# A change to a kernel

A Trainium2 kernel in Tile. Each change is traced through the code before it is run; then its result is given, and at the end why.

## The inputs

From the reference program:

~~~python
D_MODEL = 1024
BATCH = 1
SEQ = 512
DEPTH = 1
GDN_HEADS = 4
GDN_HEAD_DIM = 128
GDN_WIDTH = GDN_HEADS * GDN_HEAD_DIM
GDN_CONV = 4
GDN_CHUNK = 64
S5_GROUP = 16
S5_GROUPS = 32
S5_WIDTH = S5_GROUPS * S5_GROUP
S5_STATE = 64
DIFF_HEADS = 4
DIFF_HEAD_DIM = 64
DIFF_V_DIM = 2 * DIFF_HEAD_DIM
DIFF_WIDTH = DIFF_HEADS * DIFF_V_DIM
Q_BLOCK = 128
MIX_WIDTH = GDN_WIDTH + S5_WIDTH + DIFF_WIDTH
IN_SIZES = (GDN_WIDTH, GDN_WIDTH, GDN_WIDTH, GDN_WIDTH, GDN_HEADS, GDN_HEADS,
            S5_WIDTH,
            DIFF_HEADS * 2 * DIFF_HEAD_DIM, DIFF_HEADS * 2 * DIFF_HEAD_DIM, DIFF_WIDTH)
IN_WIDTH = sum(IN_SIZES)
D_FF = 2816
FFN_CONV = 3
EPS = 1e-6
_first_inputs = first_inputs
_narrow_inputs = first_inputs
DEPTH_2 = 2
D_MIX = 1024
MLA_HEADS = 6
MLA_Q_RANK = 256
MLA_KV_RANK = 128
MLA_NOPE = 64
MLA_ROPE = 32
MLA_V = 64
ROPE_THETA = 10000.0
POOL_WINDOWS = (2, 4, 8, 16)
POOL_GROUP = 64
POOL_WIDTH = POOL_GROUP * len(POOL_WINDOWS)
FOX_HEADS = 6
BLOCK_Q = 128
def setup_inputs(seed=0):
    out = dict(first_inputs(seed))
    for name, value in second_inputs(seed + 1).items():
        if name != "x":
            out[name + "_2"] = value
    return out
def setup_inputs(seed=0):
    import zlib
    import numpy as np
    out = dict(_drawn_inputs(seed))
    spreads = {}
    factors = {'ffn1_norm_2': 8.0,
     'ffn1_w_gu_2': 8.0,
     'ffn1_w_down_2': 8.0,
     'mix_norm_2': 8.0,
     'w_in_2': 8.0,
     'q_a_norm_2': 64.0,
     'w_q_b_2': 8.0,
     'kv_a_norm_2': 64.0,
     'w_kv_b_2': 8.0,
     'pool_w_2': 8.0,
     'pool_scale_2': 8.0,
     'fox_b_f_2': 200.0,
     'w_out_2': 8.0,
     'ffn2_norm_2': 21.374,
     'ffn2_w_gu_2': 8.0,
     'ffn2_w_down_2': 8.0,
     'final_norm_2': 22.764}
    for name, (base, spread) in spreads.items():
        noise = np.random.default_rng([zlib.crc32(name.encode()), seed]).standard_normal(out[name].shape)
        drawn = base * np.exp(spread * noise) if base else spread * noise
        out[name] = __import__('jax').numpy.asarray(drawn.astype(out[name].dtype))
    for name, factor in factors.items():
        out[name] = (out[name] * factor).astype(out[name].dtype)
    return out
~~~

## The kernel

This version passes the check below. Parts that the changes do not touch are left out, as marked.

~~~python
import math
from contextlib import ExitStack
import numpy as np
import concourse.bass as bass
import concourse.tile as tile
from concourse import mybir
F32 = mybir.dt.float32
F32R = mybir.dt.float32r
AF = mybir.ActivationFunctionType
ALU = mybir.AluOpType
PSUM = bass.MemoryType.PSUM
S = 512
D = 1024
# ... lines 14 to 16 left out
EPS = 1e-6
# ... lines 18 to 30 left out
        self.parts, self.at, self.n = [], {}, 0
    def add(self, name, a):
        a = np.asarray(a, np.float32)
        self.at[name] = (self.n, a.shape[1])
# ... lines 35 to 37 left out
        return np.ascontiguousarray(np.concatenate(self.parts, axis=1))
def by_feature(v):
    return v.reshape(-1, 128).T
def constants():
# ... lines 42 to 53 left out
    same = (i[:, None] // 64) == (i[None, :] // 64)
# ... lines 55 to 91 left out
    for q in range(4):
        rows = slice(64 * (q % 2), 64 * (q % 2) + 64)
# ... lines 94 to 105 left out
def lay_out(inputs):
    I = {k: np.asarray(v) for k, v in inputs.items()}
    A = {}
# ... lines 109 to 188 left out
    rows = lambda v: np.broadcast_to(v.reshape(1, -1), (128, v.size))
# ... lines 190 to 205 left out
    s.add("ldt", rows(I["s5_log_dt"][0]))
# ... lines 207 to 212 left out
class Slots:
    def __init__(self, n):
        self.n = n
# ... lines 216 to 221 stand in the diff
        self.xp = pool("xp", 1)
        self.xgp = pool("xgp", 1)
        self.wraw = pool("wraw", 3)
        self.whl = pool("whl", 2)
# ... lines 226 to 230 left out
        self.xT = [self.x_slot("xT", k) for k in range(KD)]
    def scope(self, es, name, bufs, **k):
        return es.enter_context(self.tc.tile_pool(name=name, bufs=bufs, reuse_waits="tile", **k))
    def psum(self, es, pp, ps, po):
        self.pp = self.scope(es, "pp", pp, space=PSUM)
        self.pm = self.scope(es, "pm", ps, space=PSUM)
        self.pa = self.scope(es, "pa", po, space=PSUM) if po else None
    def x_slot(self, name, k):
        return self.xp.tile([128, S], F32, name=f"{name}{k}", tag=f"xT{k}")
    def consts(self, pool, key, eng=None, tag=None):
        n = self.at[key].n
        t = pool.tile([128, n], F32, name=key, tag=tag or key)
        (eng or self.nc.gpsimd).dma_start(out=t, in_=self.A[key])
        return {k: t[:, o:o + w] for k, (o, w) in self.at[key].at.items()}
    def ps(self):
        return self.pm.tile([128, S], F32, name="ps", tag="ps")
# ... lines 247 to 253 stand in the diff
        kw = {} if op1 is None else dict(op1=op1)
        (eng or self.nc.vector).tensor_scalar(out=out, in0=a, scalar1=s1, scalar2=s2, op0=op0, **kw)
# ... lines 256 to 259 left out
    def split_of(self, pool, src, name, scale=None, bufs=None):
        h = pool.tile([128, S], F32R, name=name + "h", tag=name + "h", bufs=bufs)
        l = pool.tile([128, S], F32R, name=name + "l", tag=name + "l", bufs=bufs)
        self.split_into(h, l, src, scale)
        return h, l
    def split_into(self, h, l, src, scale=None):
        if scale is None:
            self.act(h, src, AF.Copy)
            self.tt(l, src, h.bitcast(F32), ALU.subtract)
        else:
            self.act(h, src, AF.Copy, scale=scale)
            self.stt(l, src, scale, h.bitcast(F32), ALU.mult, ALU.subtract)
    def weights(self, src, kt):
        n = kt * 128
        with self.tc.high_priority(130):
            raw = self.wraw.tile([128, 8 * 128], F32, name="wr", tag="wr")
            self.nc.sync.dma_start(out=raw[:, :n], in_=src.rearrange("p k n -> p (k n)"))
            h = self.whl.tile([128, 8 * 128], F32R, name="wh", tag="wh")
            l = self.whl.tile([128, 8 * 128], F32R, name="wl", tag="wl")
# ... lines 279 to 286 stand in the diff
            h, l = ready or self.weights(src[:, k0:k0 + step, :], step)
# ... lines 288 to 315 stand in the diff
            try:
                next(gen)
            except StopIteration as e:
                return e.value
    def take(self, slots, n=1):
        yield lambda: slots.n >= n
        slots.n -= n
    def rstd(self, *a, **k):
# ... lines 324 to 330 stand in the diff
            self.ts(v, s, scale, ALU.mult, eps, ALU.add)
# ... lines 332 to 339 stand in the diff
        out = (pool or self.bc).tile([128, S], F32, name=tag, tag=tag)
        self.nc.scalar.copy(out=out, in_=p)
        yield 0.25, 0.7
        return out
    def c4(self, tag, shape=(128, 4), dt=F32):
        return self.cs.tile(list(shape), dt, name=tag, tag=tag)
    def squares(self, tiles, eng=None):
        acc = None
        for t in tiles:
            t, scale = t if isinstance(t, tuple) else (t, 1.0)
            sq = self.tmp.tile([128, S], F32, name="sq", tag="sq")
            self.act(sq, t, AF.Square, scale=scale)
            if acc is None:
                acc = sq
            else:
                new = self.tmp.tile([128, S], F32, name="acc", tag="acc")
                self.tt(new, acc, sq, ALU.add, eng=eng or self.nc.gpsimd)
                acc = new
        return acc
# ... lines 359 to 365 stand in the diff
    def rsqrt(self, v):
        M = ALU.mult
        g, r, t = self.c4("cg", dt=mybir.dt.int32), self.c4("cr"), self.c4("ct")
        self.ts(g, v.bitcast(mybir.dt.int32), -0.5, M, 1597463007.0, ALU.add)
        cur = g.bitcast(F32)
        for _ in range(3):
            self.tt(t, cur, cur, M)
            self.stt(t, t, -0.5, v, M, M)
# ... lines 374 to 388 stand in the diff
            h = self.xgp.tile([128, S], F32R, name=f"xgh{k}", tag=f"xgh{k}")
            l = self.xgp.tile([128, S], F32R, name=f"xgl{k}", tag=f"xgl{k}")
            self.split_into(h, l, self.xT[k], gain[:, k:k + 1])
            xs.append((h, l))
        return xs
    def add_product(self, src, xs, scale=None):
        self.at_once(self.add_steps(src, xs, scale))
    def add_steps(self, src, xs, scale=None):
        for o in range(KD):
            p = self.product(src[o], xs)
            if scale is None:
                self.tt(self.xT[o], p, self.xT[o], ALU.add)
            else:
                self.stt(self.xT[o], p, scale, self.xT[o], ALU.mult, ALU.add)
            yield 0.65 * len(xs), 0
# ... lines 404 to 410 stand in the diff
        self.ident = self.consts(self.const, "cst_i", self.nc.scalar)["ident"]
        self.col = self.consts(self.const, "cols", self.nc.scalar)
        self.added, self.stages, self.ready = set(), 0, {}
# ... lines 414 to 419 left out
    def ffn(self, name, gain, scale=None, conv=False, before=None, last=False):
        A, nc = self.A, self.nc
        with ExitStack() as es:
            self.psum(es, 5, 3, 0)
            gp, fp = self.scope(es, "gp", 14), self.scope(es, "fp", 2)
            if before is not None:
# ... lines 426 to 428 left out
            xs, r = self.gained(gain), None
# ... lines 430 to 432 left out
            for half in range(2):
                gs = []
                for _ in range(HALF[half]):
# ... lines 436 to 451 left out
                    gs.append(self.split_of(gp, g, "gs"))
                    i += 1
                if last and half == 1:
                    self.finish(self.add_steps(A[f"{name}_d{half}"], gs, scale), fp)
                else:
                    self.add_product(A[f"{name}_d{half}"], gs, scale)
    def two_norms(self, gain):
        M = ALU.mult
        p, v = self.ps(), self.c4("cv")
        s = self.sums(p, self.squares(self.xT))
        acc2 = self.squares([(t, gain[:, k:k + 1]) for k, t in enumerate(self.xT)], eng=self.nc.vector)
        self.ts(v, s, 1.0 / D, M, EPS, ALU.add)
        r1 = self.c4("r1")
        self.nc.vector.tensor_copy(out=r1, in_=self.rsqrt(v))
        p, v = self.ps(), self.c4("cv")
        self.stt(v, self.sums(p, acc2), 1.0 / D, r1, M, M)
        self.tt(v, v, r1, M)
        self.ts(v, v, EPS, ALU.add)
        r2 = self.rsqrt(v)
# ... lines 471 to 478 stand in the diff
            self.stt(self.xT[k], self.xT[k], gain[:, k:k + 1], out[1], M, M)
        return out[0]
# ... lines 481 to 487 stand in the diff
            if k < KD - 1:
                if acc is not None:
                    new = self.tmp.tile([128, S], F32, name="acc", tag="acc")
# ... lines 491 to 504 stand in the diff
            if n % 2:
                self.act(ot[:, n], ot[:, n], AF.Copy, scale=r[:, n:n + 1])
            else:
                self.ts(ot[:, n], ot[:, n], r[:, n:n + 1], M)
            (nc.sync, nc.scalar)[n % 2].dma_start(out=self.out[0, n * 128:n * 128 + 128, :], in_=ot[:, n])
# ... lines 510 to 528 left out
    def attend(self, ap, small, room, heads, scale, po):
        late = None
        for qb in (3, 2, 1, 0):
            yield from self.take(room[qb])
            n = (qb + 1) * 128
            es = []
            for qT, kT, _, _ in heads:
                p = self.ps()
                self.mm(p[:, :n], qT[:, qb * 128:n], kT[:, :n])
# ... lines 538 to 541 left out
                es.append(e)
            pe = 0.43 * (qb + 1)
# ... lines 544 to 576 stand in the diff
            od, os5, og = [], [], []
            self.gate_done, self.n_e = False, 2
            with ExitStack() as es:
# ... lines 580 to 586 left out
                for k in range(KD):
                    self.nc.sync.dma_start(out=away[k], in_=self.xT[k])
# ... lines 589 to 594 left out
            self.xT = [self.x_slot("xT", k) for k in range(KD)]
            for k in range(KD):
                self.nc.sync.dma_start(out=self.xT[k], in_=away[k])
            with ExitStack() as es:
                self.psum(es, 2, 6, 0)
                gf, gp = (self.scope(es, n, 2) for n in ("gdf", "gdp"))
                K = self.consts(self.scope(es, "gdc", 1), "cst_m", self.nc.sync)
# ... lines 602 to 605 left out
    def first_load(self, sp):
# ... lines 607 to 616 left out
        self.hl = self.const.tile([128, 128], F32R, name="hl")
        nc.gpsimd.tensor_copy(out=self.hl, in_=zero)
        blocks = []
        for n in range(4):
            src = self.A["x"][n * 128:n * 128 + 128]
            if n < 2:
                t = [self.op.tile([128, S], F32R, name=f"x{c}", tag=f"g{c}").bitcast(F32) for c in "hl"]
                for i in range(2):
                    nc.sync.dma_start(out=t[i], in_=src[:, i * S:i * S + S])
            else:
                w = self.wraw.tile([128, D], F32, name="wr", tag="wr")
                nc.sync.dma_start(out=w, in_=src)
                t = [w[:, :S], w[:, S:]]
            blocks.append(t)
        ps = [self.pp.tile([128, S], F32, name="pp", tag="pp") for _ in range(2)]
        ps += [f() for f in (self.ps, self.ps, self.ps, self.po, self.po, self.po)]
        v2, v = self.c4("v2", (128, 4, 2)), self.c4("cv")
        self.xs = [tuple(self.xgp.tile([128, S], F32R, name=f"xg{c}{k}", tag=f"xg{c}{k}") for c in "hl")
                   for k in range(KD)]
        at = lambda half, k, n=0, w=256: ps[4 * half + k // 2][:, 256 * (k % 2) + 128 * n:][:, :w]
        cs = [slice(256 * half, 256 * half + 256) for half in range(2)]
        for half, c in enumerate(cs):
# ... lines 639 to 645 stand in the diff
                self.stt(l[:, c], at(half, k), g, h[:, c].bitcast(F32), ALU.mult, ALU.subtract)
        self.ready[12] = self.weights(self.A["w_in"][12], KD)
        for half, c in enumerate(cs):
            for k in range(KD):
                if k % 2:
                    nc.scalar.copy(out=self.xT[k][:, c], in_=at(half, k))
                else:
                    nc.vector.tensor_copy(out=self.xT[k][:, c], in_=at(half, k))
        for n in range(4):
            for i in range(2):
                sq = self.tmp.tile([128, S], F32, name="acc", tag="acc")
# ... lines 657 to 664 stand in the diff
        yield lambda: all(k in dict(o) for o in outs for k in keys)
        todo = [dict(o)[k] for o in outs for k in keys]
        steps = self.add_steps(self.A[w], todo)
        for o in range(KD):
            if pace:
                yield lambda: self.stages >= pace + o
            yield next(steps)
        self.added.add(w)
    def proj(self, unit):
        return self.product(self.A["w_in"][unit], self.xs, self.ready.pop(unit, None))
    def scaled(self, pool, p, tag, bufs=None):
        t = pool.tile([128, S], F32, name=tag, tag=tag, bufs=bufs)
        self.tt(t, p, self.r, ALU.mult)
        return t
    def diff_lambda(self, small):
# ... lines 680 to 682 left out
        for n, (a, b) in enumerate((("q1", "k1"), ("q2", "k2"))):
# ... lines 684 to 689 left out
    def diff(self, dp, small, lane, nlam, outs):
# ... lines 691 to 693 left out
        for h in (lane, lane + 2):
            slot = lambda name, k: self.x_slot(name, 4 * lane + k)
            ts = []
# ... lines 697 to 703 stand in the diff
            nc.scalar.copy(out=vt, in_=pv.rearrange("p (n v) -> p n v", n=4))
# ... lines 705 to 707 left out
            for qb in range(4):
                n = (qb + 1) * 128
                es = []
                for c in range(2):
                    rows = slice(64 * c, 64 * c + 64)
                    p = self.ps()
                    self.mm(p[:, :n], qT[rows, qb * 128:n], kT[rows, :n])
                    es.append(self.softmax(dp, small, p, n, 0.125))
                rs = small.tile([128, 1], F32, name="rs", tag="rs")
                nc.vector.reciprocal(out=rs, in_=es[1][1])
                self.stt(rs, rs, nlam, es[0][1], ALU.mult, ALU.mult)
# ... lines 719 to 725 stand in the diff
            rr = yield from self.rstd_steps([oT], 1.0 / 128, eps, keep=False)
            self.stt(oT, oT, gain, rr, ALU.mult, ALU.mult)
            outs.append((h, self.split_of(self.op, oT, "g")))
# ... lines 729 to 735 left out
    def exp_exact(self, pool, x, shape, tag):
# ... lines 737 to 739 left out
        M, A = ALU.mult, ALU.add
# ... lines 741 to 757 left out
    def s5_tables(self, sp, pr):
        nc = self.nc
        M = ALU.mult
        K = self.consts(sp, "cst_s", nc.sync)
# ... lines 762 to 834 left out
    def s5(self, sp, sq, tables, outs):
# ... lines 836 to 839 left out
        for i in range(4):
            uts.append(self.scaled(sp, self.proj(12 + i), f"su{i}"))
            yield 5.2, 0
        pool = nc.gpsimd
        for i in range(4):
            uT = uts[i]
            G = slice(8 * i, 8 * i + 8)
            sh4 = [128, 8, 8, 16]
            pw = lambda t, j0: t[:, j0:j0 + 8, G].rearrange("p j g -> p g j").unsqueeze(3).to_broadcast(sh4)
            mt = lambda t: t[:, G, :].unsqueeze(2).to_broadcast(sh4)
# ... lines 850 to 856 left out
            WB = cmul("WB", 0, B1, B2, nc.vector)
# ... lines 858 to 864 stand in the diff
                for jj in range(4):
                    self.mm(p[:, jj * 128:jj * 128 + 128], WJ[:, 4 * q + jj, :, :].rearrange("p g h -> p (g h)"),
                            C1[:, G, :])
# ... lines 868 to 890 stand in the diff
            shc = [128, 8, 64]
            ca = sq.tile([128, 512], F32, name="ca", tag="ca")
            v8 = lambda t: t.rearrange("p (g c) -> p g c", g=8)
            self.tt(v8(ca), th8[:, 0, G].unsqueeze(2).to_broadcast(shc),
                    K["chunk"].unsqueeze(1).to_broadcast(shc), M)
            self.reduced(sq, ca, [128, 512], "ca")
            sn, cs = self.sincos(sq, ca, [128, 512], "ca")
# ... lines 898 to 904 stand in the diff
            lo, hi = slice(0, 64), slice(64, 128)
# ... lines 906 to 916 left out
            m63 = lambda t, rows: v8(t)[rows, :, 0:63]
# ... lines 918 to 924 left out
            u3 = uT.rearrange("p (c j) -> p c j", j=8)
# ... lines 926 to 939 stand in the diff
                    self.mm(yv[rows, :, j], yt[rows, j, :, :].rearrange("p g h -> p (g h)"), self.ident[rows, rows],
# ... lines 941 to 943 left out
            ys.append((y1, self.split_of(self.op, y1, "o")))
            yield 1.7, 0
        y2s = []
        for o in range(4):
            p = self.product(self.A["w_glu"][o], [y[1] for y in ys])
# ... lines 949 to 952 left out
            y2s.append(y1)
            yield 2.6, 0
        rr = yield from self.rstd_steps(y2s, 1.0 / 512, EPS, tag="rstd2")
        for o in range(4):
            t = sq.tile([128, S], F32, name="s5o", tag="cac")
            self.stt(t, y2s[o], self.col["s5_norm"][:, o:o + 1], rr, M, M)
            outs.append((o, self.split_of(self.op, t, "o")))
    def gates(self, gc):
        nc = self.nc
        M = ALU.mult
# ... lines 963 to 972 stand in the diff
        beta, x, e, g = t44("beta"), t44("gx"), t44("ge"), t44("gg")
        self.act(beta, at[:, :, 0:4], AF.Exp, scale=-1.0)
# ... lines 975 to 977 left out
        self.tt(x, at[:, :, 4:8], rowc(self.col["dt_bias"]), ALU.add)
# ... lines 979 to 991 left out
        ea = gc.tile([128, 4], F32, name="ea", tag="ea")
# ... lines 993 to 999 stand in the diff
        self.mm(pc[:, 0:16], K["triu"], f(g))
        self.mm(pc[:, 16:32], K["blk"], f(g))
        gcs, gl = t44("gcs"), t44("gl")
        nc.vector.tensor_copy(out=f(gcs), in_=pc[:, 0:16])
        self.tt(f(gl), pc[:, 16:32], f(gcs), ALU.subtract)
        kd, be = t44("kd"), t44("be")
        self.act(kd, gl, AF.Exp)
        self.act(be, gcs, AF.Exp)
        self.tt(be, be, beta, M)
        self.gate = beta, g, gcs, kd, be
        self.gate_done = True
        yield 0.2, 1.0
    def gdn(self, gf, gp, K, h, locks, outs):
# ... lines 1013 to 1019 left out
        yield from self.take(first)
        qkv = []
        for c in range(3):
# ... lines 1023 to 1034 left out
            qkv.append(o)
            yield 5.2, 0
# ... lines 1037 to 1044 stand in the diff
            self.stt(at[:, n], G[:, c], gcs[:, n, h:h + 1], K["MA"], ALU.subtract, ALU.add)
            self.stt(L[:, n], G[:, c], gcs[:, n, h:h + 1], K["ML"], ALU.subtract, ALU.add)
        EG = gf.tile([128, S], F32, name="EG", tag="gcv")
        self.act(EG, G, AF.Exp)
        ends = gp.tile([128, 8], F32, name="ends", tag="ends", bufs=3)
        nc.gpsimd.tensor_copy(out=ends, in_=EG.rearrange("p (n s) -> p n s", s=64)[:, :, 63])
        self.act(at, at, AF.Exp)
        self.act(L, L, AF.Exp, scale=-1.0)
        yield 0.25, 0
        acc = self.tmp.tile([128, 4, 2, 64], F32, name="sq", tag="sq")
        for a in range(2):
            self.act(acc[:, :, 1 - a], halves(q)[:, :, a], AF.Square)
# ... lines 1057 to 1059 left out
        yield from self.take(second)
        p = self.ps()
        vq = gp.tile([128, 4], F32, name="vq", tag="vq", bufs=4)
        self.ts(vq, self.sums(p, acc.rearrange("p t a j -> p (t a j)")), 128.0 * EPS, M, 128.0 * EPS * EPS, ALU.add)
# ... lines 1064 to 1066 left out
            sq = self.tmp.tile([128, S], F32, name="sq", tag="sq")
            self.act(sq[:, :128], pk[:, n * 128:n * 128 + 128], AF.Square, accum_out=vk[:, n:n + 1])
        self.ts(vk, vk, EPS, ALU.add)
        rk = self.rsqrt(vk)
# ... lines 1071 to 1075 left out
        kk, kq = self.ps(), self.ps()
# ... lines 1077 to 1084 left out
        self.tt(at, n4(kq), at, M)
# ... lines 1086 to 1088 left out
        self.tt(kdd, n4(pk), bcn(kd[:, :, h]), M)
        pv = self.transposed([v[:, n * 128:n * 128 + 128] for n in range(4)])
# ... lines 1091 to 1104 stand in the diff
            py = self.ps()
            for n in range(4):
# ... lines 1107 to 1110 left out
            px = self.ps()
            for n in range(4):
                self.mm(px[:, n * 64:n * 64 + 64], T[:, n], Y[:, n])
            self.tt(half(X), half(X), px[:, 0:256].rearrange("p (n a b) -> p n a b", n=4, b=b), ALU.subtract)
            yield 0.45, 0.8
            if b < 32:
                T = t3("T")
                pt = self.transposed([X[:, n] for n in range(4)])
                nc.scalar.copy(out=T, in_=n4(pt))
                yield 0.25, 0
        self.stages += 1
        yield from self.take(third)
        pu, pw = self.ps(), self.ps()
# ... lines 1124 to 1126 left out
        nc.scalar.copy(out=u, in_=n4(pu))
# ... lines 1128 to 1130 left out
        nc.scalar.copy(out=wq[:, :, 0::3], in_=halves(pw))
# ... lines 1132 to 1135 left out
        ot = gp.tile([128, 4, 128], F32, name="ot", tag="ot", bufs=1)
        ss = gp.tile([128, 4], F32, name="ss", tag="ss")
        for n in range(8):
            a, tn = n % 2, n // 2
            rows, other = slice(64 * a, 64 * a + 64), slice(64 - 64 * a, 128 - 64 * a)
# ... lines 1141 to 1166 left out
                sq = self.tmp.tile([128, S], F32, name="sq", tag="sq")
# ... lines 1168 to 1177 left out
        for n in range(4):
            self.ts(ot[:, n], ot[:, n], rr[:, n:n + 1], M)
        p = self.transposed([ot[:, n] for n in range(4)])
# ... lines 1181 to 1185 left out
        outs.append((h, self.split_of(self.op, oT, "g")))
    def second_mixing(self, l):
        nc, A = self.nc, self.A
        with ExitStack() as es:
            self.psum(es, 2, 4, 2)
            self.op = self.scope(es, "op2", 7)
            cp, mp, hp, small = (self.scope(es, n, b) for n, b in (("mxc", 1), ("mxp", 1), ("mxh", 2), ("mxs", 8)))
            self.K = self.consts(cp, "cst_r")
            self.plw = mp.tile([128, 2, 128], F32, name="plw", tag="plw")
            nc.gpsimd.dma_start(out=self.plw, in_=A[f"pool_w{l}"])
            self.xs = self.gained(self.col[f"mix_norm{l}"])
            self.W = A[f"w_in2{l}"]
            self.latent = self.forget = None
            self.n_e = 2
# ... lines 1200 to 1205 stand in the diff
            parts += [(2 + 2 * p, self.mla(hp, small, room, lanes[0], p, l, oa)) for p in range(3)]
            parts += [(3 + 2 * p, self.fox(hp, small, room, lanes[1:], p, oc)) for p in range(3)]
            parts += [(1, self.pooled(hp, mp, l, ob))]
            parts += [(20, self.out_after((ob,), range(2), f"wo_pool{l}")), (21, self.out_after((oa,), range(3), f"wo_mla{l}")),
                      (22, self.out_after((oc,), range(3), f"wo_fox{l}"))]
            self.weave(parts)
    def prelude(self, mp, l):
        nc, K, W, xs = self.nc, self.K, self.W, self.xs
# ... lines 1214 to 1227 stand in the diff
        self.tt(tk[lo], psw[lo], K["sin"][lo], M)
        self.tt(kpe[lo], mixed[lo], K["cos"][lo], M)
        self.tt(kpe[lo], kpe[lo], tk[lo], ALU.add)
        yield 0.85, 0
        kva = self.scaled(mp, self.product(W[2], xs), "a2")
# ... lines 1233 to 1246 left out
        rqa = yield from self.rstd_steps(qa, 1.0 / 256, EPS, tag="rstd2")
# ... lines 1248 to 1253 left out
    def mla(self, hp, small, room, lane, pair, l, outs):
# ... lines 1255 to 1257 left out
        yield lambda: self.latent is not None
        yield from self.take(lane)
        qas, kvs, kpe, rt, rkv = self.latent
        qfs, kfs = [], []
        vT = hp.tile([128, S], F32, name="vT", tag="vT", bufs=1)
        for c in range(2):
            h, rows = 2 * pair + c, (lo, hi)[c]
            pq = self.product(A[f"w_qb{l}"][h], qas)
            qfs.append(hp.tile([128, S], F32, name="qf", tag="qf"))
            self.tt(qfs[-1], pq, rt, M)
            yield 1.3, 0
            pk = self.product(A[f"w_kvb{l}"][:, h:h + 1, :], [kvs])
            kfs.append(self.kfs[c])
            self.tt(vT[rows], pk[lo], rkv[lo], M)
# ... lines 1272 to 1278 stand in the diff
        heads = [(qfs[c], kfs[c], (lambda kb, rows=rows: vt[:, kb, rows]), rows) for c, rows in enumerate((lo, hi))]
        yield from self.attend(hp, small, room, heads, 1.0 / math.sqrt(96.0), po)
        outs.append((pair, self.split_of(self.op, po, "o")))
        lane.n += 1
    def by_token(self, hp, vT, tag):
        pv = self.transposed([vT[:, n * 128:n * 128 + 128] for n in range(4)])
        vt = hp.tile([128, 4, 128], F32, name=tag, tag=tag, bufs=1)
        self.nc.scalar.copy(out=vt, in_=pv.rearrange("p (n v) -> p n v", n=4))
        return vt
    def fox(self, hp, small, room, lanes, pair, outs):
        nc, W, xs, K = self.nc, self.W, self.xs, self.K
        M = ALU.mult
        lo, hi = slice(0, 64), slice(64, 128)
        yield from self.take(lanes[0])
        both = []
        for unit, name in ((4 + pair, "gqf"), (7 + pair, "gkf")):
            p = self.product(W[unit], xs)
            if name == "gqf":
                both.append([hp.tile([128, S], F32, name=name, tag=name, bufs=4) for _ in range(2)])
            else:
                both.append(self.gkfs[pair % 2])
            for t, rows in zip(both[-1], (lo, hi)):
                self.tt(t[lo], p[rows], self.r[rows], M)
# ... lines 1302 to 1308 stand in the diff
        yield from self.take(lanes[1])
        cum, krow = self.forget
# ... lines 1311 to 1317 left out
        heads = [(qfs[c], kfs[c], (lambda kb, rows=rows: vt[:, kb, rows]), rows) for c, rows in enumerate((lo, hi))]
        yield from self.attend(hp, small, room, heads, 0.125, po)
        outs.append((pair, self.split_of(self.op, po, "o")))
        for lane in lanes:
            lane.n += 1
    def pooled(self, hp, mp, l, outs):
# ... lines 1324 to 1326 left out
        for i in range(2):
            p = self.product(self.W[13 + i], self.xs)
# ... lines 1329 to 1334 left out
            for step in range(2 * i + 2):
                rows = hi if step == 2 * i + 1 else every
# ... lines 1337 to 1354 left out
def build(nc, A, at, upto=None):
# ... lines 1356 to 1361 left out
def kernel(**inputs):
    import concourse.bacc as bacc
    from concourse.bass_utils import run_bass_kernel_spmd
    A, at = lay_out(inputs)
# ... lines 1366 to 1370 left out
~~~

## The check

Each version is built for the chip and then run in the instruction-level simulator with its race detector on. The run must end, and the outputs must be finite and agree with the reference within bounds. A version can fail by a data race, a semaphore race, a deadlock, NaN or inf, wrong values, a read of memory that it has not written, or a refusal by the build. The simulator fills memory that was never written with NaN and refuses most reads of bytes that still belong to an earlier tile. Tile gives a tile its slot at its first write; tiles of one tag take their slots in the order in which the code first writes them, while other ready work may be reordered; a deadlock over slots is found when the kernel is built.

## Change 1, to the kernel above

~~~diff
--- before.py
+++ after.py
@@ -216,6 +216,7 @@
 class Net:
     def __init__(self, ctx, tc, A, at, out):
         self.tc, self.nc, self.A, self.out = tc, tc.nc, A, out
+        self.after_wait = False
         self.at = at
         pool = lambda name, bufs, **k: ctx.enter_context(tc.tile_pool(name=name, bufs=bufs, **k))
         self.const = pool("const", 1)
@@ -247,7 +248,13 @@
     def po(self):
         return self.pa.tile([128, S], F32, name="po", tag="po")
     def mm(self, out, lhsT, rhs, start=True, stop=True):
-        self.nc.tensor.matmul(out, lhsT=lhsT, rhs=rhs, start=start, stop=stop)
+        self.placed(self.nc.tensor.matmul(out, lhsT=lhsT, rhs=rhs, start=start, stop=stop))
+    def turn(self, out, a, ident):
+        self.placed(self.nc.tensor.transpose(out, a, ident))
+    def placed(self, ins):
+        if self.after_wait:
+            self.tc.keep_in_program_order(ins)
+            self.after_wait = False
     def tt(self, out, a, b, op, eng=None):
         (eng or self.nc.vector).tensor_tensor(out=out, in0=a, in1=b, op=op)
     def ts(self, out, a, s1, op0, s2=None, op1=None, eng=None):
@@ -279,8 +286,8 @@
             self.act(h[:, :n], raw[:, :n], AF.Copy)
             self.tt(l[:, :n], raw[:, :n], h[:, :n].bitcast(F32), ALU.subtract)
         return h, l
-    def product(self, src, xs, ready=None):
-        p = self.pp.tile([128, S], F32, name="pp", tag="pp")
+    def product(self, src, xs, ready=None, hooks=None, p=None):
+        p = self.pp.tile([128, S], F32, name="pp", tag="pp") if p is None else p
         step = len(xs) if len(xs) <= 8 else len(xs) // 2
         n, last = 0, 3 * len(xs) - 1
         for k0 in range(0, len(xs), step):
@@ -288,28 +295,31 @@
             for k, (xh, xl) in enumerate(xs[k0:k0 + step]):
                 c = slice(k * 128, k * 128 + 128)
                 for a, b in ((l, xh), (h, xl), (h, xh)):
+                    if hooks and n in hooks:
+                        hooks[n]()
                     self.mm(p, a[:, c], b, start=(n == 0), stop=(n == last))
                     n += 1
         return p
     def weave(self, parts, until=lambda: False):
         now = 0.0
-        live = [[0.0, p[0], n, p[1], p[2] if len(p) > 2 else None] for n, p in enumerate(parts)]
+        live = [[0.0, p[0], n, p[1], p[2] if len(p) > 2 else None, 0] for n, p in enumerate(parts)]
         while live and not until():
             ok = [f for f in live if f[4] is None or f[4]()]
             assert ok, "parts wait for each other"
             due = [f for f in ok if f[0] <= now]
             f = min(due, key=lambda f: (f[1], f[2])) if due else min(ok, key=lambda f: (f[0], f[1], f[2]))
             now = max(now, f[0])
+            self.after_wait = f[5] > 0
             try:
                 r = next(f[3])
             except StopIteration:
                 live.remove(f)
                 continue
             if callable(r):
-                f[0], f[4] = now, r
+                f[0], f[4], f[5] = now, r, 0
             else:
                 now += r[0]
-                f[0], f[4] = now + r[1], None
+                f[0], f[4], f[5] = now + r[1], None, r[1]
         return [(f[1], f[3], f[4]) for f in live]
     def at_once(self, gen):
         while True:
@@ -324,7 +334,7 @@
         return self.at_once(self.rstd_steps(*a, **k))
     def rstd_steps(self, tiles, scale, eps, pool=None, tag="rstd", keep=True):
         acc = self.squares(tiles)
-        yield 0, 0.7 + 0.8 * (len(tiles) > 1)
+        yield 0, 2.0 + 1.5 * (len(tiles) > 1)
         p = self.ps()
         s, v = self.sums(p, acc), self.c4("cv")
         if isinstance(eps, float):
@@ -332,8 +342,8 @@
         else:
             self.stt(v, s, scale, eps, ALU.mult, ALU.add)
         r = self.rsqrt(v)
-        yield 0.3, 2.5
-        yield from self.spread(p, r)
+        yield 0.45, 4.5
+        p = yield from self.spread(r)
         if not keep:
             yield 0.25, 0
             return p
@@ -359,7 +369,7 @@
     def sums(self, p, t):
         s = self.c4("cu")
         for n in range(4):
-            self.nc.tensor.transpose(p[:, n * 128:n * 128 + 128], t[:, n * 128:n * 128 + 128], self.ident)
+            self.turn(p[:, n * 128:n * 128 + 128], t[:, n * 128:n * 128 + 128], self.ident)
         self.nc.vector.tensor_reduce(out=s, in_=p.rearrange("p (n f) -> p n f", n=4), axis=mybir.AxisListType.X,
                                      op=ALU.add)
         return s
@@ -374,15 +384,17 @@
             self.stt(r, t, 1.5, cur, ALU.add, M)
             cur = r
         return r
-    def spread(self, p, r):
-        nc = self.nc
+    def spread(self, r):
+        nc, p = self.nc, self.ps()
         hl, rT = self.hl, self.tmp.tile([128, 4, 128], F32R, name="rT", tag="acc")
         nc.vector.tensor_copy(out=hl[:, 0:4], in_=r)
         self.tt(hl[:, 4:8], r, hl[:, 0:4].bitcast(F32), ALU.subtract)
-        nc.tensor.transpose(p[:, 0:128], hl.bitcast(F32), self.ident)
+        self.turn(p[:, 0:128], hl.bitcast(F32), self.ident)
         self.tt(rT, p[:, 0:128].unsqueeze(1).to_broadcast([128, 4, 128]), self.sel, ALU.mult)
-        yield 0.1, 1.0
+        yield 0.11, 1.9
+        p = self.ps()
         self.mm(p, self.ones, rT.rearrange("p n t -> p (n t)"))
+        return p
     def gained(self, gain):
         xs = []
         for k in range(KD):
@@ -404,7 +416,7 @@
     def transposed(self, blocks, rows=128):
         p = self.ps()
         for n, b in enumerate(blocks):
-            self.nc.tensor.transpose(p[:, n * 128:n * 128 + rows], b, self.ident[:rows, :rows])
+            self.turn(p[:, n * 128:n * 128 + rows], b, self.ident[:rows, :rows])
         return p
     def run(self):
         nc = self.nc
@@ -471,8 +483,7 @@
         self.tt(r2, r2, r1, M)
         out = []
         for r, tag in ((r2, "rstd"), (r1, "rstd2")):
-            p = self.ps()
-            self.at_once(self.spread(p, r))
+            p = self.at_once(self.spread(r))
             out.append(self.bc.tile([128, S], F32, name=tag, tag=tag))
             self.nc.scalar.copy(out=out[-1], in_=p)
         for k in range(KD):
@@ -481,7 +492,11 @@
     def finish(self, steps, fp):
         nc, M = self.nc, ALU.mult
         ot = self.fin.tile([128, 4, D], F32, name="ot")
-        acc, sq = None, None
+        acc, sq, late = None, None, None
+        def output(k, t):
+            self.after_wait = True
+            p = self.transposed([t[:, n * 128:n * 128 + 128] for n in range(4)])
+            nc.scalar.copy(out=ot[:, :, k * 128:k * 128 + 128], in_=p.rearrange("p (n f) -> p n f", n=4))
         for k, _ in enumerate(steps):
             sq = self.tmp.tile([128, S], F32, name="sq", tag="sq")
             self.act(sq, self.xT[k], AF.Square)
@@ -491,14 +506,16 @@
                     self.tt(new, acc, sq, ALU.add, eng=nc.gpsimd)
                     sq = new
                 acc = sq
+            if late is not None:
+                output(*late)
             t = fp.tile([128, S], F32, name="tg", tag="tg")
             self.ts(t, self.xT[k], self.col["final2"][:, k:k + 1], M)
-            p = self.transposed([t[:, n * 128:n * 128 + 128] for n in range(4)])
-            nc.scalar.copy(out=ot[:, :, k * 128:k * 128 + 128], in_=p.rearrange("p (n f) -> p n f", n=4))
+            late = k, t
         p, v = self.ps(), self.c4("cv")
         for n in range(4):
             for i, t in enumerate((acc, sq)):
                 self.mm(p[:, n:n + 1], t[:, n * 128:n * 128 + 128], self.one, start=(i == 0), stop=(i == 1))
+        output(*late)
         self.ts(v, p[:, 0:4], 1.0 / D, M, EPS, ALU.add)
         r = self.rsqrt(v)
         for n in range(4):
@@ -544,33 +561,35 @@
             if late is None:
                 yield pe, 0
             else:
-                yield pe, max(0.0, 1.6 + 0.4 * late[1] - pe)
+                yield pe, max(0.1, 3.0 + 0.45 * late[1] - pe)
                 yield from self.weighted(ap, room, heads, *late, po)
             late = es, qb
-        yield 0, 1.0
+        yield 0, 1.5
         yield from self.weighted(ap, room, heads, *late, po)
     def weighted(self, ap, room, heads, es, qb, po):
         n = (qb + 1) * 128
+        yield from self.take(self.turned)
         ats = []
         for e in es:
             pt = self.transposed([e[:, kb * 128:kb * 128 + 128] for kb in range(qb + 1)])
             ats.append(ap.tile([128, S], F32, name="at", tag="at", bufs=2))
             self.nc.scalar.copy(out=ats[-1][:, :n], in_=pt[:, :n])
         room[qb].n += 1
-        yield 0.22 * (qb + 1), 0.6 + 0.15 * qb
+        yield 0.22 * (qb + 1), 1.2 + 0.25 * qb
         for kb in range(qb + 1):
             for (_, _, vtok, rows), at in zip(heads, ats):
                 self.mm(po[rows, qb * 128:n], vtok(kb), at[:, kb * 128:kb * 128 + 128], start=(kb == 0), stop=(kb == qb))
+        self.turned.n += 1
         yield 0.24 * (qb + 1) + 0.24, 0
     def pv(self, ap, a, qb, vtok, out):
         n = (qb + 1) * 128
         pt = self.transposed([a[:, kb * 128:kb * 128 + 128] for kb in range(qb + 1)])
         at = ap.tile([128, S], F32, name="at", tag="at", bufs=2)
         self.nc.scalar.copy(out=at[:, :n], in_=pt[:, :n])
-        yield 0.06 * (qb + 1), 0.8
+        yield 0.11 * (qb + 1), 1.1 + 0.15 * qb
         for kb in range(qb + 1):
             self.mm(out, vtok(kb), at[:, kb * 128:kb * 128 + 128], start=(kb == 0), stop=(kb == qb))
-        yield 0.21 * (qb + 1), 0
+        yield 0.25 * (qb + 1), 0
     def first_mixing(self):
         with ExitStack() as outer:
             self.op, gc = self.scope(outer, "op", 4), self.scope(outer, "gdg", 1)
@@ -639,7 +658,7 @@
             for n in range(2):
                 for k in range(KD):
                     b = blocks[2 * half + n][k // 4]
-                    nc.tensor.transpose(at(half, k, n, 128), b[:, (k % 4) * 128:(k % 4) * 128 + 128], self.ident)
+                    self.turn(at(half, k, n, 128), b[:, (k % 4) * 128:(k % 4) * 128 + 128], self.ident)
             for k in range(KD):
                 (h, l), g = self.xs[k], gain[:, k:k + 1]
                 self.act(h[:, c], at(half, k), AF.Copy, scale=g)
@@ -657,8 +676,7 @@
                 self.act(sq, blocks[n][i], AF.Square, accum_out=v2[:, n, i:i + 1])
         self.tt(v, v2[:, :, 0], v2[:, :, 1], ALU.add)
         self.ts(v, v, 1.0 / D, ALU.mult, EPS, ALU.add)
-        p = self.ps()
-        self.at_once(self.spread(p, self.rsqrt(v)))
+        p = self.at_once(self.spread(self.rsqrt(v)))
         self.r = self.bc.tile([128, S], F32, name="rstd", tag="rstd")
         nc.scalar.copy(out=self.r, in_=p)
     def out_after(self, outs, keys, w, pace=0):
@@ -697,7 +715,7 @@
             for c, name in enumerate(("dq", "dk", "dv")):
                 ts.append(slot(name, c))
                 self.tt(ts[-1], self.proj(3 * h + c), self.r, ALU.mult)
-                yield 5.2, (0, 0, 1.0)[c]
+                yield 5.4, (0, 0, 1.5)[c]
             qT, kT, vT = ts
             pv = self.transposed([vT[:, n * 128:n * 128 + 128] for n in range(4)])
             vt = slot("dvt", 3).rearrange("p (n v) -> p n v", n=4)
@@ -719,7 +737,7 @@
                 self.stt(eps[:, qb:qb + 1], es[0][1], EPS, es[0][1], ALU.mult, ALU.mult)
                 a = es[0][0]
                 self.stt(a[:, :n], es[1][0][:, :n], rs, a[:, :n], ALU.mult, ALU.add)
-                yield 0.42 * (qb + 1), 3.0
+                yield 0.42 * (qb + 1), 4.0 + 0.5 * qb
                 yield from self.pv(dp, a, qb, lambda kb: vt[:, kb, :], po[:, qb * 128:n])
             oT = slot("do", 2)
             nc.scalar.copy(out=oT, in_=po)
@@ -858,7 +876,7 @@
             W = cmul("W", 8, C1, C2, pool)
             WJ = t4("w4j")
             nc.scalar.copy(out=WJ.rearrange("p j g h -> p g j h"), in_=WB)
-            yield 0, 4.5
+            yield 0, 6.0
             KT = sq.tile([128, 8, 128], F32, name="KT", tag="KT")
             for q in range(2):
                 p = self.ps()
@@ -868,23 +886,24 @@
                 self.tt(KT[:, 4 * q:4 * q + 4, :], p.rearrange("p (j c) -> p j c", j=4),
                         K["bd16"].unsqueeze(1).to_broadcast([128, 4, 128]), M)
             self.stt(KT[:, 7, :], self.ident, self.col["s5_d"][:, i:i + 1], KT[:, 7, :], M, ALU.add)
+            yield 0.9, 2.5
             WT = sq.tile([128, 8, 128], F32, name="WT", tag="WT")
             for q in range(2):
                 p = self.transposed([WB[:, 4 * q + g, :, :].rearrange("p j h -> p (j h)") for g in range(4)])
                 nc.scalar.copy(out=WT[:, 4 * q:4 * q + 4, :], in_=p.rearrange("p (g s) -> p g s", g=4))
-            yield 2.2, 0
+            yield 0.9, 0
             uv = uT.rearrange("p (c j) -> p j c", j=8)
             ut = sq.tile([64, 8, 8, 16], F32, name="ut", tag="w4j")
             for q in range(2):
                 p = self.ps()
                 for jj in range(4):
-                    nc.tensor.transpose(p[0:64, jj * 128:jj * 128 + 128], uv[:, 4 * q + jj, :], self.ident)
+                    self.turn(p[0:64, jj * 128:jj * 128 + 128], uv[:, 4 * q + jj, :], self.ident)
                 nc.scalar.copy(out=ut[:, :, 4 * q:4 * q + 4, :].rearrange("p g j h -> p j g h"),
                                in_=p[0:64].rearrange("p (j g h) -> p j g h", j=4, g=8))
-            yield 0.5, 1.5
+            yield 0.9, 2.0
             p = self.ps()
             for g in range(8):
-                nc.tensor.transpose(p[:, 64 * g:64 * g + 64], ut[:, g, :, :].rearrange("p j h -> p (j h)"),
+                self.turn(p[:, 64 * g:64 * g + 64], ut[:, g, :, :].rearrange("p j h -> p (j h)"),
                                     self.ident[0:64, 0:64])
             U = sq.tile([128, 8, 64], F32, name="U", tag="z0")
             nc.scalar.copy(out=U, in_=p.rearrange("p (g c) -> p g c", g=8))
@@ -898,7 +917,7 @@
             rho = sq.tile([128, 512], F32, name="rho", tag="rho")
             nc.vector.tensor_copy(out=v8(rho), in_=th8[:, 1, G].unsqueeze(2).to_broadcast(shc))
             nc.vector.memset(v8(rho)[:, :, 0:1], 0.0)
-            yield 0.5, 1.0
+            yield 0.5, 1.5
             X = self.ps()
             for g in range(8):
                 self.mm(X[:, 64 * g:64 * g + 64], WT[:, g, :], U[:, g, :])
@@ -926,14 +945,14 @@
             yield 0.9, 0
             for tau in range(8):
                 self.mm(yv[:, :, tau:], KT[:, 7 - tau, :], u3[:, :, :8 - tau], start=(tau == 0), stop=False)
-            yield 3.9, 3.0
+            yield 3.9, 5.0
             py = self.ps()
             for g in range(8):
                 rows, o = slice(64 * (g // 4), 64 * (g // 4) + 64), slice(128 * (g % 4), 128 * (g % 4) + 128)
                 self.mm(py[rows, o], zc[:, g, :], W[:, g, :, :].rearrange("p j h -> p (j h)"))
             yt = sq.tile([128, 8, 4, 16], F32, name="yt", tag="can")
             nc.scalar.copy(out=yt.rearrange("p j g h -> p g j h"), in_=py.rearrange("p (g j h) -> p g j h", g=4, j=8))
-            yield 1.7, 1.0
+            yield 0.9, 1.6
             for j in range(8):
                 for q in range(2):
                     rows = slice(64 * q, 64 * q + 64)
@@ -963,10 +982,10 @@
         p = self.proj(16)
         ab = self.tmp.tile([8, S], F32, name="ab", tag="sq")
         self.tt(ab, p[0:8], self.r[0:8], M)
-        yield 5.2, 1.0
+        yield 5.4, 1.5
         pt = self.ps()
         for n in range(4):
-            nc.tensor.transpose(pt[:, 8 * n:8 * n + 8], ab[:, n * 128:n * 128 + 128], self.ident[0:8, 0:8])
+            self.turn(pt[:, 8 * n:8 * n + 8], ab[:, n * 128:n * 128 + 128], self.ident[0:8, 0:8])
         t44 = lambda tag: gc.tile([128, 4, 4], F32, name=tag, tag=tag)
         at = gc.tile([128, 4, 8], F32, name="abt", tag="abt")
         nc.vector.tensor_copy(out=at, in_=pt[:, 0:32].rearrange("p (n c) -> p n c", n=4))
@@ -993,7 +1012,7 @@
         self.act(ea, self.col["a_log"], AF.Exp)
         self.ts(ea, ea, -1.0, M)
         self.tt(g, g, rowc(ea), M)
-        yield 0.2, 4.0
+        yield 0.2, 7.0
         f = lambda t: t.rearrange("p n h -> p (n h)")
         K = self.consts(self.tmp, "cst_g", nc.sync, "acc")
         pc = self.ps()
@@ -1037,8 +1056,7 @@
         q, k, v = qkv
         yield lambda: self.gate_done
         beta, g, gcs, kd, be = self.gate
-        G = self.ps()
-        yield from self.spread(G, gcs[:, :, h])
+        G = yield from self.spread(gcs[:, :, h])
         at, L = t3("attn", 3), t3("L")
         for n in range(4):
             c = slice(n * 128, n * 128 + 128)
@@ -1091,14 +1109,14 @@
         vb = t3("vb")
         self.tt(vb, n4(pv), bcn(bk), M)
         first.n += 1
-        yield 2.2, 1.0
+        yield 2.2, 2.0
         X, T = t3("X"), t3("T")
         pl = self.transposed([L[:, n] for n in range(4)])
         self.tt(X, n4(pl), cn(K["m1"]), M)
         self.tt(X, cn(self.ident), X, ALU.subtract)
         self.tt(T, L, cn(K["m1l"]), M)
         self.tt(T, cn(self.ident), T, ALU.subtract)
-        yield 0.25, 1.5
+        yield 0.45, 2.5
         for b in (2, 4, 8, 16, 32):
             half = lambda t: t.rearrange("p n (a two b) -> p n a two b", two=2, b=b)[:, :, :, 1, :]
             half1 = lambda t: t.rearrange("p (a two b) -> p a two b", two=2, b=b)[:, :, 1, :]
@@ -1200,6 +1218,7 @@
             tile_of = lambda tag: hp.tile([128, S], F32, name=tag, tag=tag, bufs=1)
             self.kfs = [tile_of(f"kf{c}") for c in range(2)]
             self.gkfs = [[tile_of(f"gkf{n}{c}") for c in range(2)] for n in range(2)]
+            self.turned = Slots(1)
             room, lanes = [Slots(1) for _ in range(4)], [Slots(n) for n in (1, 2, 1)]
             oa, ob, oc = [], [], []
             parts = [(0, self.prelude(mp, l))]
@@ -1214,14 +1233,22 @@
         M = ALU.mult
         t1 = lambda name, tag: mp.tile([128, S], F32, name=name, tag=tag)
         lo, hi = slice(0, 64), slice(64, 128)
+        factors = self.rstd_steps(self.xT, 1.0 / D, EPS)
+        next(factors)
+        def step():
+            self.after_wait = True
+            try:
+                next(factors)
+            except StopIteration as e:
+                self.r = e.value
+            self.after_wait = False
         p = self.product(W[3], xs)
-        self.r = self.rstd(self.xT, 1.0 / D, EPS)
+        pa = [self.product(W[0], xs, hooks={6: step})]
+        pa.append(self.product(W[1], xs, hooks={3: step, 12: step}, p=self.ps()))
+        step()
         mixed = self.scaled(mp, p, "a3")
-        yield 5.2, 0
-        qa = []
-        for i in range(2):
-            qa.append(self.scaled(mp, self.product(W[i], xs), f"a{i}"))
-            yield 5.2, 0
+        qa = [self.scaled(mp, q, f"a{i}") for i, q in enumerate(pa)]
+        yield 16.3, 1.0
         psw = self.ps()
         self.mm(psw, K["perm"], mixed)
         kpe, tk = t1("kpe", "kpe"), t1("tk", "tk")
@@ -1272,7 +1299,7 @@
             self.tt(kfs[-1][hi], pk[hi], rkv[hi], M)
             if pair == 0:
                 nc.gpsimd.tensor_scalar(out=kfs[-1][lo], in0=kpe[lo], scalar1=1.0, scalar2=None, op0=M)
-            yield 0.65, 0.8 * c
+            yield 0.68, 2.0 * c
         vt = self.by_token(hp, vT, "vt")
         yield 0.45, 0
         po = self.po()
@@ -1302,7 +1329,7 @@
             yield 5.2, 0
         qfs, kfs = both
         vT = self.scaled(hp, self.product(W[10 + pair], xs), "fv", bufs=1)
-        yield 5.2, 0.8
+        yield 5.4, 1.5
         vt = self.by_token(hp, vT, "fvt")
         yield 0.45, 0
         yield lambda: self.forget is not None
~~~

### Trace

1. The hunks, in order.
- `__init__`, `mm`, `turn`, `placed`: a flag `after_wait`; the next TensorE instruction goes to `tc.keep_in_program_order`.
- `product`: optional `hooks` and an outside PSUM tile `p`.
- `weave`: a sixth field holds the last wait and sets `after_wait`.
- `rstd_steps`, `spread`: `spread` takes two `ps` tiles of its own and returns the second.
- `sums`, `transposed`, `first_load`, `s5`, `gates`: `transpose` becomes `turn`, operands unchanged.
- `two_norms`, `first_load`, `gdn`: callers use the returned tile.
- `finish`: the transposes of `tg` move one trip later.
- `attend`, `pv`, `diff`, `s5`, `gates`, `gdn`, `mla`, `fox`: new yield times; one new yield in `s5`.
- `weighted`, `second_mixing`: a lock `turned = Slots(1)` around tag `at` (bufs 2).
- `prelude`: the rstd steps are interleaved with products W[0] and W[1]; W[1] goes into a `ps` tile.

2. `placed`. Does the ordering request close a cycle? It takes the instruction returned by the builder. An order along the program's own sequence points backwards only, as data edges do; a wait for a slot can point forwards, to a reader later in the program. The Trainium skill does not say what `keep_in_program_order` does, so no finding rests on it. `f[5]` is 0 at start and after a callable yield, a number otherwise, so `f[5] > 0` is always defined.

3. `prelude`, run by hand. Pools are `self.psum(es, 2, 4, 2)`: `pp` 2, `ps` 4, `po` 2, eight banks, unchanged. `xs` has 8 entries, so n runs 0..23.
- `next(factors)` writes the squares and stops at the first yield.
- W[3] goes to `pp` slot 1, W[0] to `pp` slot 2.
- Hook 6 of W[0]: `p = self.ps()` (A), `sums`, `rsqrt`; stop at `yield 0.45, 4.5`. A's last reader is the `tensor_reduce`.
- `p=self.ps()` (D) is first written at n = 0 of W[1].
- Hook 3: `spread` writes B by `turn`, reads it into `rT`, stops at `yield 0.11, 1.9`.
- Hook 12: C gets `mm(p, self.ones, rT)`; `keep` is True, so the copy to `rstd` follows; stop at `yield 0.25, 0.7`.
- The last `step()` meets `StopIteration` and sets `self.r`.
Four steps match the four resumptions. `self.r` is set before `mixed = self.scaled(mp, p, "a3")`. A, D, B, C fit four slots. A third `pp` tile would have waited on `mixed`, hence on C; `p=self.ps()` avoids that.

4. Do the hooks break an accumulation? The Trainium skill, PSUM — Partial Sum Buffer, states that a first matmul clears written-bits only in the bank of its output. A, B, C are [128, 512] fp32 tiles, 2048 bytes a partition, a bank each, apart from W[0]'s and W[1]'s banks. The open sums keep their bits. `rT` shares tag `acc` with the squares' sum, whose last readers are the transposes at hook 6, earlier in the program.

5. Do other parts see `self.r` too early? `prelude` has priority 0 and runs to `yield 16.3, 1.0` in its first step, so `self.r` is new before `pooled` or `fox` start. During the 1.0 wait they may run earlier than before. `qa` and `mixed` sit in SBUF under tags `a0`, `a1`, `a3`, and no PSUM tile is held over that yield. `mla` and `fox` still wait on `self.latent` and `self.forget`.

6. `spread` over its yield. `hl` is written and read by the transpose within one step, so two parts cannot mix it. The first `ps` tile dies at `self.tt(rT, ...)`, before the yield; the old code held it across. This lowers `ps` pressure. The second tile is written whole by one `mm` with start True. In `gdn`, G is read by the `stt` lines and `act(EG, G, ...)` in the same step as its write. With `keep=False`, `p` is held over `yield 0.25, 0`, as before. In `two_norms` with `ps` 3, four tiles follow in sequence, each read out before the next is needed.

7. `rT` over the longer wait, 1.9 against 1.0. `rT` holds an `acc` slot until the `mm`. If other parts first-write as many `acc` tiles as `tmp` has slots in that window, and TensorE work ahead of the `mm` depends on them, slots form a cycle. The same holds for `acc`/`sq` over `yield 0, 2.0 + 1.5`, and `ab` (tag `sq`) in `gates`. The size of `tmp` is left out (lines 226 to 230). No cycle follows from the printed lines; the exposure is real.

8. `finish`. Trip 0: `late` is None, `tg0` written. Trip 1: `output(0, tg0)` is issued, then `tg1` written. Trip 7: `output(6, tg6)`, then `tg7`. After the loop `output(7, tg7)` follows the sums. `fp` has 2 slots, and `tg(k)` needs the slot of `tg(k-2)`, read one trip earlier. All eight column blocks 0..1023 of `ot` are written before the scaling reads `ot[:, n]`. The sum tile `p` stays live while `output` takes a second `ps`: 2 of 3, and different banks. `acc` and `sq` are read as before. The sum groups at columns 0..3 run one after another, each complete before the next start. A left-over `after_wait = True` is consumed by the first `turn`.

9. `turned`. `weighted` writes two `at` tiles, one per head, into bufs 2, and reads them after a yield. With a longer wait, a second part could write `at` tiles whose slots free only at later matmuls. The lock is taken before the writes and `self.turned.n += 1` follows the matmuls, so that window is closed. `take` yields a test and decrements at once on resumption, so two parts cannot both pass. The holder waits on nothing but time between take and release, so "parts wait for each other" cannot arise from it. A part waiting for `turned` holds `room[qb]` and the next room; those free once it enters. The printed callers of `attend` are `mla` and `fox`, both under `second_mixing`, which sets `turned` before `weave`.

10. `pv` in `diff`. Each lane holds one `at` over its yield; two lanes (`lane, lane + 2` covers four heads) fit bufs 2. The exponent tiles over `yield ..., 4.0 + 0.5 * qb` are held longer; `softmax` and the use of `n_e` are left out.

11. `s5`. The new yield comes after KT is complete and before `WT`. No PSUM tile crosses it. `WB` stays live in SBUF; `ut` reuses `w4j` after WJ's last matmul, earlier in the program. `X`, `yv` and `py` keep their lines; `yv` is held over a longer wait of 5.0, in a pool whose line is left out.

12. Weighing. No new operand type appears, no bank count grows, and every moved read has its writer earlier in the program. The remaining risk is a slot cycle from the new interleaving (steps 7, 10, 11), then a refusal tied to the ordering call; neither follows from printed lines. The riskiest new access is the accumulation of W[1] in a `ps` tile while B and C are written inside it, closed by `p=self.ps()` with four `ps` slots. The forecast is a pass.

Verdict before the run: it passes the check (chance of passing: 66 in 100).

### Result

The version passed the check. It also gave the right result on a Trainium2 chip.

## Why change 1 passed

A near version deadlocked:

~~~text
DeadlockException: Deadlock detected!
Tile fvt_11118 (needed by I-11119, InstTensorCopy from kernel.py::1311) is waiting for a slot of tag 'fvt' (without tag= or offset=, a tile's tag is its name) of pool 'mxh' (bufs=1); all of that tag's slots are held by fvt_10834.
Tile at_11286 (needed by I-11287, InstTensorCopy from kernel.py::574) is waiting for a slot of tag 'at' (without tag= or offset=, a tile's tag is its name) of pool 'mxh' (bufs=2); all of that tag's slots are held by at_11276, at_11282.
[cut]
~~~

From that version to this one (the hunks that bear on the fault; 3 others are left out):

~~~diff
--- before.py
+++ after.py
@@ -344,5 +344,5 @@
         r = self.rsqrt(v)
         yield 0.45, 4.5
-        yield from self.spread(p, r)
+        p = yield from self.spread(r)
         if not keep:
             yield 0.25, 0
@@ -385,6 +385,6 @@
             cur = r
         return r
-    def spread(self, p, r):
-        nc = self.nc
+    def spread(self, r):
+        nc, p = self.nc, self.ps()
         hl, rT = self.hl, self.tmp.tile([128, 4, 128], F32R, name="rT", tag="acc")
         nc.vector.tensor_copy(out=hl[:, 0:4], in_=r)
@@ -393,5 +393,7 @@
         self.tt(rT, p[:, 0:128].unsqueeze(1).to_broadcast([128, 4, 128]), self.sel, ALU.mult)
         yield 0.11, 1.9
+        p = self.ps()
         self.mm(p, self.ones, rT.rearrange("p n t -> p (n t)"))
+        return p
     def gained(self, gain):
         xs = []
@@ -568,4 +569,5 @@
     def weighted(self, ap, room, heads, es, qb, po):
         n = (qb + 1) * 128
+        yield from self.take(self.turned)
         ats = []
         for e in es:
@@ -578,4 +580,5 @@
             for (_, _, vtok, rows), at in zip(heads, ats):
                 self.mm(po[rows, qb * 128:n], vtok(kb), at[:, kb * 128:kb * 128 + 128], start=(kb == 0), stop=(kb == qb))
+        self.turned.n += 1
         yield 0.24 * (qb + 1) + 0.24, 0
     def pv(self, ap, a, qb, vtok, out):
@@ -1218,4 +1219,5 @@
             self.kfs = [tile_of(f"kf{c}") for c in range(2)]
             self.gkfs = [[tile_of(f"gkf{n}{c}") for c in range(2)] for n in range(2)]
+            self.turned = Slots(1)
             room, lanes = [Slots(1) for _ in range(4)], [Slots(n) for n in (1, 2, 1)]
             oa, ob, oc = [], [], []
~~~

The weakest place is tag `at` in `weighted`. A call writes two tiles into `bufs=2`, yields, then reads them in the `po` matmuls. The change lengthens that yield from `0.6 + 0.15 * qb` to `1.2 + 0.25 * qb`.

The rule is the check's slot rule applied to the code: a tile takes its slot at its first write, and a slot frees only after its holder's readers. The near version's message shows `at_11286` waiting while `at_11276` and `at_11282` hold both slots. A second part wrote a third `at` tile before the first part issued its matmuls. Those matmuls likely sat behind TensorE work that needed the copy into that third tile; the message is cut. The `fvt` wait is likely downstream.

`yield from self.take(self.turned)` before the writes and `self.turned.n += 1` after the matmuls admit one part at a time. The near version also held its `ps` tile across `yield 0.11, 1.9`, and `rstd_steps` held it across `yield 0.45, 4.5`. While it is held, `transposed` has one slot fewer; in `second_mixing` only `prelude` holds one, and it ends before `mla` starts. Both differences went in together; no run of either alone is shown. Tile reported the deadlock while building, so no program reached a chip.

The trace in hindsight. The forecast was right. Step 9 decided it: it named the third `at` tile and the `turned` lock, the tag in the near version's message. Step 6 named the second difference, the `ps` tile no longer held across the yield. One clause of step 9 is false: it says both rooms of a waiting part free once it enters, but `room[qb].n += 1` in `weighted` frees only the room of that call, and the next room frees in the part's following call. The verdict does not rest on that clause. Step 6 counts only the four `ps` tiles of `spread` in `two_norms`; with the two for `sums` there are six. Step 2 left `keep_in_program_order` unexplained. Steps 7, 10 and 11 rested on left-out lines: the size of `tmp`, `softmax` and `n_e`, the pool of `yv`. The pass settles those slot doubts for this build, and the chip run gave the right result. Step 12 ranked W[1] in a `ps` tile as the riskiest access, while the near version's message points at `at`.

To carry over. When a change lengthens a yield in interleaved generator parts, count the tiles of each tag that are held across that yield against `bufs`, including those another part can write meanwhile. Then find the lock or the release that bounds the count.
